# A change to a kernel

A Trainium2 kernel in raw Bass. Each change is traced through the code before it is run; then its result is given, and at the end why.

## The inputs

From the reference program:

~~~python
D_MODEL = 1024
BATCH = 1
SEQ = 512
DEPTH = 1
PLE_DIM = 256
D_RG = D_MODEL // 2
RG_BLOCKS = 8
RG_BLOCK = D_RG // RG_BLOCKS
CONV_WIDTH = 4
RG_C = 8.0
D_HG = D_MODEL // 2
HG_HEAD_DIM = 128
HG_HEADS = D_HG // HG_HEAD_DIM
HG_CHUNK = 64
D_MIX = D_RG + D_HG
D_IN = 2 * D_RG + 4 * D_HG
EPS = 1e-6
DEPTH_2 = 4
CTX_LEN = 256
GRID_W = 64
N_MIXERS = 3
N_CONV_LAYERS = (DEPTH_2 + 2) // N_MIXERS
N_RWKV_LAYERS = (DEPTH_2 + 1) // N_MIXERS
N_ATTN_LAYERS = DEPTH_2 // N_MIXERS
CONV_WIDTH_2 = 31
RWKV_HEAD = 64
RWKV_HEADS = D_MODEL // RWKV_HEAD
DECAY_LORA = 64
ICLR_LORA = 64
ATTN_HEAD = 128
ATTN_Q_HEADS = D_MODEL // 64
ATTN_KV_HEADS = ATTN_Q_HEADS // 2
ATTN_GROUP = ATTN_Q_HEADS // ATTN_KV_HEADS
ATTN_QW = ATTN_Q_HEADS * ATTN_HEAD
ATTN_KVW = ATTN_KV_HEADS * ATTN_HEAD
Q_BLOCK = 128
ROPE_THETA = 10000.0
AXIS_DIM = ATTN_HEAD // 2
NORM_EPS = 1e-6
LN_EPS = 1e-5
GN_EPS = 64e-5
_drawn_inputs = setup_inputs
def setup_inputs(seed=0):
    out = dict(first_inputs(seed))
    for name, value in second_inputs(seed + 1).items():
        if name != "x":
            out[name + "_2"] = value
    return out
def setup_inputs(seed=0):
    import zlib
    import numpy as np
    out = dict(_drawn_inputs(seed))
    spreads = {}
    factors = {'conv_b': 2.735,
     'rg_ba': 8.0,
     'rg_bx': 6.442,
     'hg_lb': 8.0,
     'ple_norm_w': 2.824,
     'b_ple_gate': 2.79,
     'norm_g_2': 2.88,
     'conv_db_2': 4.808,
     'conv_ln_g_2': 5.447,
     'conv_ln_b_2': 6.332,
     'rwkv_w1_2': 8.0,
     'rwkv_w2_2': 8.0,
     'rwkv_a0_2': 3.354,
     'rwkv_a1_2': 2.955,
     'rwkv_a2_2': 2.873,
     'rwkv_ln_g_2': 8.0,
     'rwkv_ln_b_2': 8.0,
     'attn_q_g_2': 8.0,
     'attn_k_g_2': 8.0,
     'final_g_2': 2.864}
    for name, (base, spread) in spreads.items():
        noise = np.random.default_rng([zlib.crc32(name.encode()), seed]).standard_normal(out[name].shape)
        drawn = base * np.exp(spread * noise) if base else spread * noise
        out[name] = jnp.asarray(drawn.astype(out[name].dtype))
    for name, factor in factors.items():
        out[name] = (out[name] * factor).astype(out[name].dtype)
    return out
~~~

## The kernel

This version passes the check below. Parts that the changes do not touch are left out, as marked.

~~~python
from contextlib import ExitStack
import numpy as np
import concourse.bass as bass
from concourse import mybir
P = 128
D = 1024
DT = D // P
TX, TC = 512, 256
TT = TX + TC
CH = 64
NCX, NCC = TX // CH, TC // CH
NSTEP = NCX + NCC
# ... lines 13 to 180 left out
def two_blocks(nc, xT, pT, ctxT, vectors, consts, rope, weights, outT):
# ... lines 182 to 190 left out
    with ctx:
        X = ap(sb("stream", [P, DT, TT]))
# ... lines 193 to 199 left out
        TINY = ap(sb("tiny", [P, 128]))
# ... lines 201 to 219 left out
        def C(name, k=0, n=None):
            a = CT[name][0] + k
            return CON[:, a:a + (CT[name][1] if n is None else n)]
# ... lines 223 to 269 left out
        def vtt(o, a, b, op=ALU.mult):
            return nc.vector.tensor_tensor(o, a, b, op)
        def vts(o, a, s1, s2=None, op0=ALU.mult, op1=None):
            if s2 is None:
# ... lines 274 to 338 left out
        def tile_product(pe, o, width, area=None, start=True, stop=True, fresh=None, used=None, mods=(0, (), 0), behind=None):
# ... lines 340 to 344 left out
            Hh, Hl = (PARTS["H"][:, e] for e in range(2)) if area is None else area
            for k in range(DT):
                if fresh is not None:
# ... lines 348 to 351 left out
                if used is not None and k < DT - 1:
# ... lines 353 to 355 left out
                if behind is not None and behind[0] == k:
                    behind[1](pe)
            last.then_inc(blocks_done, 1)
        def split_tiles(src, width, limit, area=None):
            base = next_use("split", len(src))
            Hh, Hl = (PARTS["H"][:, e] for e in range(2)) if area is None else area
# ... lines 362 to 404 left out
        class Sums:
            def __init__(self, width, sq, acc, finished, psum=None, source=lambda m: X[:, m, :]):
                self.width, self.sq, self.acc, self.finished, self.source = width, sq, acc, finished, source
                self.psum = RSTD if psum is None else psum
# ... lines 409 to 427 left out
        def layer_input(layer, T_, width, limit, more_gain=None):
# ... lines 429 to 432 left out
            def vector(v):
                mod_gain(layer, len(halves))
                if more_gain is not None:
# ... lines 436 to 451 left out
        weight_parts("one")
# ... lines 453 to 456 left out
        e_ready, e_asked = sem("e_ready"), sem("e_asked")
# ... lines 458 to 486 left out
        with nc.Block() as block:
            @block.sync
            def _(sp):
# ... lines 490 to 497 left out
                sp.wait_ge(e_ready, 2)
# ... lines 499 to 588 left out
            def _(v):
# ... lines 590 to 613 left out
                def small_vectors():
# ... lines 615 to 621 left out
                    v.wait_ge(e_ready, 2)
                    E_ = TINY[:, 56:60]
                    dlink(vts(t2, E_, 2.0, None, ALU.add))
                    dlink(nc.vector.reciprocal(t2, t2))
                    dlink(vtt(t2, t2, E_))
# ... lines 627 to 643 left out
                v.wait_ge(e_ready, 3)
# ... lines 645 to 702 left out
            def _(a):
# ... lines 704 to 741 left out
                act(TINY[:, 56:60], t1, ACT.Exp, scale=-1.0).then_inc(e_ready, 1)
                act(TINY[:, 60:68], TINY[:, 48:56], ACT.Exp).then_inc(e_ready, 1)
# ... lines 744 to 753 left out
                act(RSTD[:, 0:TX], RSTD[:, 0:TX], ACT.Exp, scale=-0.5).then_inc(e_ready, 1)
# ... lines 755 to 807 left out
        def plain_split(src, width, ready=None):
            def high(a, base, base_low):
                for k, x_ in enumerate(src):
                    if ready is not None:
# ... lines 812 to 818 left out
        def add_products(stage, width, gate, ahead=2, split=None, mods=(), sums=None, bring=None, stream=None, splits_first=False):
# ... lines 820 to 825 left out
            with nc.Block() as block:
                @block.sync
                def _(sp):
                    if bring is not None:
# ... lines 830 to 872 left out
                def _(v):
# ... lines 874 to 879 left out
                    for m in range(DT):
                        if stream is not None:
                            v.wait_ge(*stream(m))
                        v.wait_ge(blocks_done, PSTART[stage] + m + 1)
                        for a, b, c in halves:
                            p = PS[:, (m % 2) * 1024 + a:(m % 2) * 1024 + b]
                            if gate is None:
# ... lines 887 to 913 left out
        with nc.Block() as block:
# ... lines 915 to 953 left out
            def _(a):
# ... lines 955 to 979 left out
                act(R1, S1_, ACT.Exp, scale=-0.5).then_inc(e_ready, 1)
                a.wait_ge(e_asked, 2)
                alink(act(RSTD, RSTD, ACT.Ln, scale=1.0 / D, bias=EPSC[EPS]))
                act(RSTD, RSTD, ACT.Exp, scale=-0.5).then_inc(e_ready, 1)
            @block.vector
            def _(v):
# ... lines 986 to 1019 left out
                v.wait_ge(e_ready, 4)
# ... lines 1021 to 1023 left out
                v.wait_ge(e_ready, 5)
# ... lines 1025 to 1279 left out
        XX = take(DT, TT)
# ... lines 1281 to 1306 left out
        in_loaded = [sem(f"in_loaded{q}") for q in range(8)]
        first_v = [s for s in seq if s[0] != "lora"].index(("v", 2, 0)) + 1
        with nc.Block() as block:
            @block.sync
            def _(sp):
# ... lines 1312 to 1317 left out
                for q in (4, 5, 1, 6, 7, 0, 2):
                    sp.dma_start(X[:, q, :], rwkv_dram[0, q]).then_inc(in_loaded[q], 16)
# ... lines 1320 to 1323 left out
            def _(v):
                def lerp(mu, k):
                    for a, b, c in HALF:
                        stt(LF[:, k, a:b], XX[:, k, a:b], V("rwkv_mu_2", mu * DT + k),
# ... lines 1328 to 1334 left out
                def neighbours(k):
                    v.wait_ge(in_hi, base_shifted + 4 * k + 2)
                    for a, b, c in HALF:
                        n, o = b - a, hoff[c]
                        dve_chain.inc(vtt(XX[:, k, a:b], HP[:, k, o - 1:o - 1 + n], HP[:, k, o + 1:o + 1 + n], ALU.add))
                def first_mix(k):
                    v.wait_ge(in_hi, base_shifted + 4 * k + 4)
                    for j, (a, b, c) in enumerate(HALF):
                        v.wait_ge(dve_chain.sem, dve_chain.base + dve_chain.n - 1 + j)
                        stt(LF[:, k, a:b], XX[:, k, a:b], HALFMU[:, k:k + 1], LF[:, k, a:b], ALU.mult, ALU.add).then_inc(l_ready, 1)
                def differences():
                    for k in range(DT):
                        for a, b, c in HALF:
                            n, o = b - a, hoff[c]
                            dve_chain.inc(stt(XX[:, k, a:b], XX[:, k, a:b], 0.5, HP[:, k, o:o + n], ALU.mult, ALU.subtract))
# ... lines 1350 to 1476 left out
        HALFC = NSTEP // 2
        NLV = 5
        NCHAIN = NSTEP - 2
        XX = take(8, HALFC, 2, 2, CH)
# ... lines 1481 to 1488 left out
        OS, KK, RS, C_, E_, D_, KF, B0, BON, RT, YT, CM = (take(TT) for _ in range(12))
# ... lines 1490 to 1492 left out
        def bk_plane(w):
            return w % 3
# ... lines 1495 to 1498 left out
        IN = X.rearrange("p k t -> p (k t)").rearrange("p (q t) -> p q t", q=8)
        DECAY = float(np.exp(-0.5))
        HS = (slice(0, 64), slice(64, 128))
        NUNIT = 2 * NPAIR
        def chunk3(t):
            return t.rearrange("p (n t) -> p n t", t=CH)
        def pair4(t):
            return t.rearrange("p (j s t) -> p j s t", s=2, t=CH)
# ... lines 1507 to 1545 left out
        FIRST, LAST = -1, NUNIT + 3
# ... lines 1547 to 1549 left out
        for p in range(FIRST, LAST):
            for name, e in FILLS:
                w = fill_unit(name, p)
                if w is not None:
# ... lines 1554 to 1573 left out
        (t_done, t_copied, ob_done, q_done, pq_ready, n_masked, chain_done, state_ready, scanned, e_ready, d_ready,
         kf_ready, kt_ready, bk_ready, b0_ready, a_ready, r_ready, kk_squared, kk_root, kk_ready, bon_added, bon_scaled, bon_ready,
         rt_ready, y_ready, y_out, setup_done, ebc_ready) = (sem(n) for n in (
             "t_done", "t_copied", "ob_done", "q_done", "pq_ready", "n_masked", "chain_done", "state_ready", "scanned",
             "e_ready", "d_ready", "kf_ready", "kt_ready", "bk_ready", "b0_ready", "a_ready", "r_ready", "kk_squared", "kk_root",
             "kk_ready", "bon_added", "bon_scaled", "bon_ready", "rt_ready", "y_ready", "y_out", "setup_done",
# ... lines 1580 to 1582 left out
        def at(job, name, p, *args):
            w = fill_unit(name, p)
            return job(w, *args) if w is not None else None
        def scan_tensor(pe):
# ... lines 1587 to 1594 left out
            def values(i, e):
                pe.wait_ge(in_loaded[2], 16 * (i + 1))
                turned("VT", lambda i, j: IN[:, 2, j * P:j * P + P])(i, e)
            b_turned = turned("BT", lambda w, j: XX[:, bk_plane(w), j, 0, :, :].rearrange("p h t -> p (h t)"))
            k_turned = turned("KT", lambda w, j: XX[:, bk_plane(w), j, 1, :, :].rearrange("p h t -> p (h t)"))
# ... lines 1600 to 1636 left out
            def products(w, jj):
                if jj == 0:
                    pe.wait_ge(bk_ready, 2 * (w + 1))
# ... lines 1640 to 1645 left out
                for j in range(2):
                    for x in range(2):
                        for par in range(2):
                            for h in range(2):
                                last = mm(o[h][HS[par], j, x, :], XX[HS[h], bk_plane(w), 2 * jj + j, x, par, :],
# ... lines 1651 to 1653 left out
            def first_inverse(w):
# ... lines 1655 to 1657 left out
                for j in range(HALFC):
                    for par in range(2):
                        for h in range(2):
                            last = mm(o[h][HS[par], j, :], AR[w % 3][HS[h], 2 * j + par, 0, :], XX[HS[h], bk_plane(w), j, 0, par, :])
# ... lines 1662 to 1686 left out
            def a_values(w):
# ... lines 1688 to 1694 left out
                for j in range(HALFC):
                    for h in range(2):
                        for par in range(2):
                            last = mm(o[par][HS[h], j, :], XX[HS[par], aa_plane(w), j, 1, h, :], VT_[w // 2 % 2][HS[par], 2 * j + h, :])
# ... lines 1699 to 1716 left out
            def m_and_r(w, k):
# ... lines 1718 to 1726 left out
                b, g = bk_plane(w), rr_plane(w)
                for j in range(3):
                    for h in range(2):
                        for par in range(2):
                            last = mm(o[par][HS[h], j, :, :], AW[w % 2][HS[par], 2 * (3 * k + j) + h, 0, :], XX[HS[par], b:g + 1:g - b, 3 * k + j, 0, h, :])
                            if (j, h) == (2, 1):
                                last.then_inc(*done_inc("MR", w, 2 * k + par))
            def own_values(w):
# ... lines 1735 to 1739 left out
                for j in range(HALFC):
                    for h in range(2):
                        for par in range(2):
                            mm(o[par][HS[h], j, :], XX[HS[par], bk_plane(w), j, 0, h, :], AW[w % 2][HS[par], 2 * j + h, 1, :], True, False)
                        for par in range(2):
                            last = mm(o[par][HS[h], j, :], XX[HS[par], bk_plane(w), j, 1, h, :], VT_[w // 2 % 2][HS[par], 2 * j + h, :], False, True)
# ... lines 1746 to 1759 left out
            def outputs(w):
# ... lines 1761 to 1765 left out
                for j in range(HALFC):
                    for h in range(2):
                        for par in range(2):
                            mm(o[par][HS[h], j, :], AW[w % 2][HS[par], 2 * j + h, 1, :], XX[HS[par], rr_plane(w), j, 0, h, :], j == 0, False)
                        for par in range(2):
                            last = mm(o[par][HS[h], j, :], VT_[w // 2 % 2][HS[par], 2 * j + h, :], XX[HS[par], rr_plane(w), j, 1, h, :], False, False)
# ... lines 1772 to 1784 left out
            for p in range(FIRST, LAST):
# ... lines 1786 to 1841 left out
        def scan_vector(v):
            XXM = XX.rearrange("p v j x s t -> p v (j x) s t")
# ... lines 1844 to 1852 left out
            def decayed_r(w):
                v.wait_ge(in_loaded[0], 16 * (w // 2 + 1))
                v.wait_ge(d_ready, w + 1)
                if w >= 3:
                    for par in range(2):
                        v.wait_ge(*done_at("O", w - 3, par))
                vtt(AR[w % 3][:, :, 1, :], chunk3(IN[:, 0, :]), chunk3(D_)).then_inc(r_ready, 1)
            def cumulate(w):
                d, i = w % 2, w // 2
                o = 1 if d == 0 else -1
                v.wait_ge(in_loaded[4 + d], 16 * (i + 1))
                if w > 0:
                    v.wait_ge(d_ready, w)
                    v.wait_ge(e_ready, w)
                nc.vector.tensor_tensor_scan(C_[:, ::o], CM, IN[:, 4 + d, ::o], 0.0, ALU.mult, ALU.add).then_inc(scanned, 1)
            def normal_kk(i):
                v.wait_ge(kk_root, i + 1)
                if i > 0:
                    v.wait_ge(b0_ready, 2 * i)
                    v.wait_ge(a_ready, 2 * i)
                stt(KK, IN[:, 1, :], V("rwkv_k_k_2", i), RS, ALU.mult, ALU.mult).then_inc(kk_ready, 1)
            def decayed_a(w):
                d = w % 2
                v.wait_ge(d_ready, w + 1)
                v.wait_ge(kk_ready, w // 2 + 1)
                A = AR[w % 3][:, :, 0, :]
                into, source = (slice(1, CH), slice(0, CH - 1)) if d == 0 else (slice(0, CH - 1), slice(1, CH))
                edge, last = (slice(0, 1), slice(CH - 1, CH)) if d == 0 else (slice(CH - 1, CH), slice(0, 1))
                nc.vector.tensor_copy(EBC[w % 4].rearrange("p (n o) -> p n o", o=1), chunk3(D_)[:, :, last]).then_inc(ebc_ready, 1)
                vts(A[:, :, edge], chunk3(KK)[:, :, edge], -1.0)
                stt(A[:, :, into], chunk3(KK)[:, :, into], -1.0, chunk3(D_)[:, :, source], ALU.mult, ALU.mult).then_inc(a_ready, 1)
            def bonus_values(i, e):
                v.wait_ge(*done_at("BO", i, e))
                vtt(BONV[i % 3][:, cols(e)], PS[:, fill_bank("BO", i, e) * 512:fill_bank("BO", i, e) * 512 + HALFC * CH],
                    IN[:, 2, cols(e)]).then_inc(*read_inc("BO", i, e))
            def k_turned(w, e):
                v.wait_ge(*done_at("KT", w, e))
                o = PS[:, fill_bank("KT", w, e) * 512:fill_bank("KT", w, e) * 512 + 3 * P].rearrange("p (j s t) -> p j s t", j=3, s=2)
                nc.vector.tensor_copy(XX[:, bk_plane(w), 3 * e:3 * e + 3, 1, :, :], o).then_inc(*read_inc("KT", w, e))
            def m_and_r_plus(w, k):
                for par in range(2):
                    v.wait_ge(*done_at("MR", w, 2 * k + par))
                    if k == 1 and par == 0:
                        v.wait_ge(r_ready, w + 1)
                    o = bank32(fill_bank("MR", w, 2 * k + par))
                    chunks = slice(6 * k + par, 6 * k + 6, 2)
                    R_ = AR[w % 3][:, chunks, 1, :]
                    vtt(MT[:, chunks, :], o[:, :, 0, :], identb[:, 0:3, :], ALU.add)
                    vtt(R_, o[:, :, 1, :], R_, ALU.add).then_inc(*read_inc("MR", w, 2 * k + par))
            def decayed_values(w):
                v.wait_ge(ebc_ready, w + 1)
                for par in range(2):
                    v.wait_ge(*done_at("NP", w, par))
                    eb = EBC[w % 4][:, par::2].rearrange("p (n o) -> p n o", o=1).broadcast_to([P, HALFC, CH])
                    vtt(NE[:, par::2, :], bank3(fill_bank("NP", w, par)), eb).then_inc(*read_inc("NP", w, par))
            def next_state(w, st):
                u = chunk_of(w % 2, st)
                v.wait_ge(chain_done, NCHAIN * w + st)
                v.wait_ge(*read_at("NP", w, u % 2))
                stt(NE[:, u, :], S_, EBC[w % 4][:, u:u + 1], NE[:, u, :], ALU.mult, ALU.add).then_inc(state_ready, 1)
            def mask_products(w, jj):
                for h in range(2):
                    v.wait_ge(*done_at("G", w, 2 * jj + h))
                    if w >= 2 and jj == 0:
                        v.wait_ge(n_masked, level(w - 2, NLV - 1, 1))
                    m = C("wkv_mask", w % 2 * P, P).rearrange("p (y o t) -> p y o t", y=2, o=1).broadcast_to([P, 2, 4, CH])
                    b = fill_bank("G", w, 2 * jj + h)
                    o = PS[:, b * 512:b * 512 + 512].rearrange("p (z y t) -> p y z t", z=4, y=2)
                    a, r = aa_plane(w), rr_plane(w)
                    vtt(XXM[:, a:r + 1:r - a, 4 * jj:4 * jj + 4, h, :], o, m).then_inc(*read_inc("G", w, 2 * jj + h))
            def inverse_update(w, lv):
                for h in range(2):
                    n = level(w, lv, h)
                    v.wait_ge(q_done, n)
                    if lv == 0:
                        v.wait_ge(p_started, 2 * (w + 1))
                    else:
                        v.wait_ge(pq_ready, n - 2)
                    pq = PQ[w % 2][:, h::2, :]
                    vtt(pq, bank3(h), pq, ALU.add).then_inc(pq_ready, 1)
            def p_start(w):
                for h in range(2):
                    v.wait_ge(*done_at("A", w, h))
                    vtt(PQ[w % 2][:, h::2, :], bank3(fill_bank("A", w, h)), first_mask(w % 2)).then_inc(*read_inc("A", w, h))
            def p_diagonal(w):
                for h in range(2):
                    v.wait_ge(*read_at("A", w, h))
                    vtt(PQ[w % 2][:, h::2, :], PQ[w % 2][:, h::2, :], identb, ALU.add).then_inc(p_started, 1)
            def normal_out(i):
                v.wait_ge(rt_ready, i + 1)
                dlink(vtt(YT, YT, RT))
            def finish_out(i):
                for e in range(2):
                    v.wait_ge(*read_at("BO", i, e))
                dlink(stt(YT, YT, V("rwkv_ln_g_2", i), BONV[i % 3], ALU.mult, ALU.add))
                v.wait_ge(in_loaded[3], 16 * (i + 1))
                stt(YT, YT, V("rwkv_ln_b_2", i), IN[:, 3, :], ALU.add, ALU.mult).then_inc(y_ready, 1)
            def add_output(w, e):
                v.wait_ge(*done_at("O", w, e))
# ... lines 1952 to 1965 stand in the diff
                    m_and_r_plus(w3, 1)
                    decayed_values(w3)
                if two:
                    inverse_update(w2, 1)
                if three:
                    m_and_r_plus(w3, 0)
                    next_state(w3, 1)
                if two:
                    k_turned(w2, 0)
                    k_turned(w2, 1)
                if three:
                    next_state(w3, 2)
                if one:
                    mask_products(w1, 0)
                if three:
                    next_state(w3, 3)
                if two:
                    inverse_update(w2, 2)
                if one:
                    mask_products(w1, 1)
                if three:
                    next_state(w3, 4)
                    next_state(w3, 5)
                if one:
                    mask_products(w1, 2)
                if three:
                    next_state(w3, 6)
                if two:
                    inverse_update(w2, 3)
                if one:
                    p_start(w1)
                if three:
                    next_state(w3, 7)
                if one:
                    p_diagonal(w1)
                if one and w1 % 2 == 1:
                    for e in range(2):
# ... lines 2003 to 2009 stand in the diff
                if two:
                    inverse_update(w2, 4)
                if three:
                    next_state(w3, 10)
                if wc < NUNIT:
                    cumulate(wc)
                if fill_unit("RC", p - 1) is not None:
                    finish_out(fill_unit("RC", p - 1))
                if fill_unit("RC", p) is not None:
                    normal_out(fill_unit("RC", p))
                if three and w3 % 2 == 1:
                    for e in range(2):
                        add_output(w3, e)
            finish_out(NPAIR - 1)
        def scan_scalar(a):
            a.preload_act_table_set(LN_EXP)
            def t_copy(w, lv, e):
                a.wait_ge(t_done, level(w, lv, e))
                act(T1[:, e::2, :], bank3(e), ACT.Copy).then_inc(t_copied, 1)
            def turned_copy(name, w, e, out):
                a.wait_ge(*done_at(name, w, e))
                o = PS[:, fill_bank(name, w, e) * 512:fill_bank(name, w, e) * 512 + 3 * P].rearrange("p (j s t) -> p j s t", j=3, s=2)
                act(out, o, ACT.Copy).then_inc(*read_inc(name, w, e))
            def b_turned(w, e):
                turned_copy("BT", w, e, XX[:, bk_plane(w), 3 * e:3 * e + 3, 0, :, :])
            def v_turned(i, e):
                turned_copy("VT", i, e, VT_[i % 2][:, half(e), :].rearrange("p (j s) t -> p j s t", s=2))
            def p_turned(lv, w, e):
                turned_copy(f"P{lv}" if lv else "PI", w, e, PT[w % 2][:, half(e), :].rearrange("p (j s) t -> p j s t", s=2))
            def a_turned(w, e):
                a.wait_ge(*done_at("AT", w, e))
                act(AW[w % 2][:, half(e), 0, :], bank3(fill_bank("AT", w, e)), ACT.Copy).then_inc(*read_inc("AT", w, e))
            def av_copy(w, e):
                a.wait_ge(*done_at("AV", w, e))
                act(AW[w % 2][:, e::2, 1, :], bank3(fill_bank("AV", w, e)), ACT.Copy).then_inc(*read_inc("AV", w, e))
            def wu_copy(w, k):
                for h in range(2):
                    a.wait_ge(*done_at("WU", w, 2 * k + h))
                for h in range(2):
                    act(AW[w % 2][:, 6 * k + h:6 * k + 6:2, :, :], bank32(fill_bank("WU", w, 2 * k + h)), ACT.Copy).then_inc(*read_inc("WU", w, 2 * k + h))
            def grown(w):
                a.wait_ge(scanned, w + 1)
                if w > 0:
                    a.wait_ge(bk_ready, 2 * w)
                act(E_, C_, ACT.Exp, scale=DECAY).then_inc(e_ready, 1)
            def decayed(w):
                if w > 0:
                    a.wait_ge(r_ready, w)
                    a.wait_ge(a_ready, w)
                act(D_, C_, ACT.Exp, scale=-DECAY).then_inc(d_ready, 1)
            def k_factor(w):
                d, i = w % 2, w // 2
                a.wait_ge(in_loaded[6 + d], 16 * (i + 1))
                if w == 0:
                    a.wait_ge(setup_done, 5)
                if w > 0:
                    a.wait_ge(bk_ready, 2 * w - 1)
                act(KF, IN[:, 6 + d, :], ACT.Identity, scale=V("rwkv_k_a_2", i), bias=OMKA[:, i:i + 1]).then_inc(kf_ready, 1)
            def kk_square(i):
                a.wait_ge(in_loaded[1], 16 * (i + 1))
                if i > 0:
                    a.wait_ge(kk_ready, i)
                act(RS, IN[:, 1, :], ACT.Square, scale=V("rwkv_k_k_2", i)).then_inc(kk_squared, 1)
            def kk_log(i, e):
                a.wait_ge(*done_at("KS", i, e))
                act(RS[:, cols(e)], PS[:, fill_bank("KS", i, e) * 512:fill_bank("KS", i, e) * 512 + HALFC * CH],
                    ACT.Ln, bias=EPSC[1e-12]).then_inc(*read_inc("KS", i, e))
            def kk_inverse_root(i):
                for e in range(2):
                    a.wait_ge(*read_at("KS", i, e))
                act(RS, RS, ACT.Exp, scale=-0.5).then_inc(kk_root, 1)
            def bonus_scale(i):
                a.wait_ge(bon_added, i + 1)
                act(BON, BON, ACT.Identity, scale=BSC[:, i:i + 1], bias=BBI[:, i:i + 1]).then_inc(bon_scaled, 1)
            def out_square(i):
                if i > 0:
                    a.wait_ge(y_out, 16 * i)
                for e in range(2):
                    a.wait_ge(*done_at("RC", i, e))
                    act(YT[:, cols(e)], PS[:, fill_bank("RC", i, e) * 512:fill_bank("RC", i, e) * 512 + HALFC * CH],
                        ACT.Copy).then_inc(*read_inc("RC", i, e))
                for e in range(2):
                    a.wait_ge(*read_at("RC", i, e))
                    act(SQ[:, cols(e)], YT[:, cols(e)], ACT.Square).then_inc(out_squared, 1)
            def out_log(i, e):
                a.wait_ge(*done_at("RS", i, e))
                if e == 0 and i > 0:
                    a.wait_ge(y_ready, i)
                act(RT[:, cols(e)], PS[:, fill_bank("RS", i, e) * 512:fill_bank("RS", i, e) * 512 + HALFC * CH],
                    ACT.Ln, scale=1.0 / CH, bias=EPSC[GN_EPS]).then_inc(*read_inc("RS", i, e))
            def out_inverse_root(i):
                for e in range(2):
                    a.wait_ge(*read_at("RS", i, e))
                act(RT, RT, ACT.Exp, scale=-0.5).then_inc(rt_ready, 1)
            def first_output(w, e):
                a.wait_ge(*done_at("O", w, e))
                act(chunk3(OS)[:, e::2, :], bank3(fill_bank("O", w, e)), ACT.Copy).then_inc(*read_inc("O", w, e))
            for p in range(FIRST, LAST):
                w1, w2, w3, wp = p, p - 1, p - 2, p + 1
                one, two, three, prep = (0 <= n < NUNIT for n in (w1, w2, w3, wp))
                new_pair = fill_unit("KS", p)
                read_pair = fill_unit("RC", p)
                even_pair = fill_unit("VT", p)
                def T(lv):
                    if two:
                        t_copy(w2, lv, 0)
                        t_copy(w2, lv, 1)
                def turned(lv):
                    if two:
                        p_turned(lv, w2, 0)
                        p_turned(lv, w2, 1)
                T(0)
                if three:
                    wu_copy(w3, 1)
                    wu_copy(w3, 0)
                turned(1)
# ... lines 2126 to 2136 stand in the diff
                    grown(wp)
                    decayed(wp)
                if two:
                    av_copy(w2, 0)
                    av_copy(w2, 1)
                turned(3)
                if even_pair is not None:
                    v_turned(even_pair, 0)
                    v_turned(even_pair, 1)
                if new_pair is not None:
                    kk_log(new_pair, 0)
                    kk_log(new_pair, 1)
                    kk_inverse_root(new_pair)
                if one and w1 % 2 == 0:
                    bonus_scale(w1 // 2)
                T(3)
                if read_pair is not None:
                    out_square(read_pair)
                turned(4)
                T(4)
                if two:
                    a_turned(w2, 0)
                    a_turned(w2, 1)
                if read_pair is not None:
                    out_log(read_pair, 0)
                    out_log(read_pair, 1)
                    out_inverse_root(read_pair)
                turned(5)
                if one:
                    p_turned(0, w1, 0)
                    p_turned(0, w1, 1)
                if three and w3 % 2 == 0:
                    for e in range(2):
                        first_output(w3, e)
        def scan_pool(gp):
            def maskb6(lv):
                return C("inv_mask", (lv + 2) * CH, CH).rearrange("p (o s t) -> p o s t", o=1, s=1).broadcast_to([P, 3, 2, CH])
            def off_blocks(w, lv):
                for e in range(2):
                    n = level(w, lv, e)
                    if lv == 0:
                        for j in range(6):
                            gp.wait_ge(*read_at("G", w, j))
                    if n > 4:
                        gp.wait_ge(t_done, level(w, lv, 1) - 4)
                    nc.gpsimd.tensor_tensor(NT[(NLV * w + lv) % 2][:, half(e), :].rearrange("p (j s) t -> p j s t", s=2), XX[:, aa_plane(w), 3 * e:3 * e + 3, 0, :, :], maskb6(lv),
                                            ALU.mult).then_inc(n_masked, 1)
            def scaled_k(w):
                gp.wait_ge(kf_ready, w + 1)
                gp.wait_ge(in_loaded[1], 16 * (w // 2 + 1))
                nc.gpsimd.tensor_tensor(KF, KF, IN[:, 1, :], ALU.mult).then_inc(kt_ready, 1)
            def grown_k(w):
                gp.wait_ge(kt_ready, w + 1)
                gp.wait_ge(e_ready, w + 1)
                if w >= 3:
                    gp.wait_ge(*done_at("NP", w - 3, 0))
                    gp.wait_ge(*done_at("MR", w - 3, 0))
                nc.gpsimd.tensor_tensor(XX[:, bk_plane(w), :, 1, :, :], pair4(KF), pair4(E_), ALU.mult).then_inc(bk_ready, 1)
            def grown_b(w):
                gp.wait_ge(kk_ready, w // 2 + 1)
                gp.wait_ge(in_loaded[6 + w % 2], 16 * (w // 2 + 1))
                gp.wait_ge(bk_ready, 2 * w + 1)
                nc.gpsimd.tensor_tensor(B0, KK, IN[:, 6 + w % 2, :], ALU.mult).then_inc(b0_ready, 1)
                gp.wait_ge(b0_ready, w + 1)
                nc.gpsimd.tensor_tensor(XX[:, bk_plane(w), :, 0, :, :], pair4(B0), pair4(E_), ALU.mult).then_inc(bk_ready, 1)
            def bonus_add(i):
                if i > 0:
                    for e in range(2):
                        gp.wait_ge(*done_at("BO", i - 1, e))
                gp.wait_ge(in_loaded[6], 16 * (i + 1))
                gp.wait_ge(in_loaded[7], 16 * (i + 1))
                nc.gpsimd.tensor_tensor(BON, IN[:, 6, :], IN[:, 7, :], ALU.add).then_inc(bon_added, 1)
            def bonus_weights(i):
                gp.wait_ge(bon_scaled, i + 1)
                plink(nc.gpsimd.tensor_tensor(BON, BON, IN[:, 1, :], ALU.mult))
                gp.wait_ge(in_loaded[0], 16 * (i + 1))
                nc.gpsimd.tensor_tensor(BON, BON, IN[:, 0, :], ALU.mult).then_inc(bon_ready, 1)
            for p in range(FIRST, LAST):
                w1, w2, wp = p, p - 1, p + 1
                one, two, prep = (0 <= n < NUNIT for n in (w1, w2, wp))
                if two:
                    off_blocks(w2, 2)
                if prep:
                    scaled_k(wp)
                if two:
                    off_blocks(w2, 3)
                if one and w1 % 2 == 0:
                    bonus_add(w1 // 2)
                if two:
# ... lines 2226 to 2231 stand in the diff
                if one:
                    off_blocks(w1, 0)
                    off_blocks(w1, 1)
        def scan_sync(sp):
            def load(q, i):
                sp.dma_start(IN[:, q, :], rwkv_dram[i, q]).then_inc(in_loaded[q], 16)
            def k_row(i):
                if i > 0:
                    sp.wait_ge(kt_ready, 2 * i)
                    sp.wait_ge(kk_ready, i)
                    sp.wait_ge(bon_ready, i)
                load(1, i)
            def a_rows(i):
                if i > 0:
                    sp.wait_ge(b0_ready, 2 * i)
                    sp.wait_ge(bon_added, i)
                load(6, i)
                load(7, i)
            def r_row(i):
                if i > 0:
                    sp.wait_ge(r_ready, 2 * i)
                    sp.wait_ge(bon_ready, i)
                load(0, i)
            def v_row(i):
                if i > 0:
                    for e in range(2):
                        sp.wait_ge(*read_at("BO", i - 1, e))
                load(2, i)
            def w_rows(i):
                if i > 0:
                    sp.wait_ge(scanned, 2 * i - 1)
                load(4, i)
                if i > 0:
                    sp.wait_ge(scanned, 2 * i)
                load(5, i)
            def gate_row(i):
                if i > 0:
                    sp.wait_ge(y_ready, i)
                load(3, i)
            def store(i):
                sp.wait_ge(y_ready, i + 1)
                sp.dma_start(y_dram[i], YT).then_inc(y_out, 16)
            w_rows(1)
            for i in range(NPAIR):
                if i + 1 < NPAIR:
                    k_row(i + 1)
                    a_rows(i + 1)
                    r_row(i + 1)
                    v_row(i + 1)
                if i + 2 < NPAIR:
                    w_rows(i + 2)
                if i > 1:
                    store(i - 2)
                if i > 0:
                    gate_row(i - 1)
            store(NPAIR - 2)
            gate_row(NPAIR - 1)
            store(NPAIR - 1)
            sp.wait_ge(y_out, 16 * NPAIR)
        with nc.Block() as block:
            @block.sync
            def _(sp):
                scan_sync(sp)
            @block.tensor
            def _(pe):
                scan_tensor(pe)
            @block.vector
            def _(v):
                scan_vector(v)
            @block.scalar
            def _(a):
                scan_scalar(a)
            @block.gpsimd
            def _(gp):
                scan_pool(gp)
        memory("rwkv_out", True)
        take = carve()
        YR = take(DT, TT)
        sq, acc = take(2, TT), take(TT)
        def bring_back(sp, base_hi):
            for k in range(DT):
                sp.dma_start(YR[:, k, :], y_dram[k]).then_inc(in_loaded[k], 16)
            for k in range(DT):
                sp.wait_ge(split_hi, base_hi + k + 1)
                sp.dma_start(X[:, k, :], x_dram[:, k * TT:(k + 1) * TT]).then_inc(in_loaded[k], 16)
        add_products("rwkvout", TT, lambda m, c: MODL[:, 1, 16 + m, c:c + 1], 2,
                     split=plain_split([YR[:, k, :] for k in range(DT)], TT, lambda k: (in_loaded[k], 16 * (NPAIR + 1))),
                     bring=bring_back, stream=lambda m: (in_loaded[m], 16 * (NPAIR + 2)), sums=([sq[:, 0, :], sq[:, 1, :]], acc), mods=[(7, 4 * 512, take(256), (2, ()), (1, 2, 4), 5, 6)])
# ... lines 2320 to 2678 left out
~~~

## The check

Each version is built for the chip and then run in the instruction-level simulator with its race detector on. The run must end, and the outputs must be finite and agree with the reference within bounds. A version can fail by a data race, a semaphore race, a deadlock, NaN or inf, wrong values, a read of memory that it has not written, or a refusal by the build. The simulator fills memory that was never written with NaN and refuses most reads of bytes that still belong to an earlier tile.

## Change 1, to the kernel above

~~~diff
--- before.py
+++ after.py
@@ -1952,14 +1952,25 @@
                 v.wait_ge(*read_at("O", w - 1, e))
                 o = chunk3(OS)[:, e::2, :]
                 vtt(o, bank3(fill_bank("O", w, e)), o, ALU.add).then_inc(*read_inc("O", w, e))
+            def first_grown_b():
+                v.wait_ge(in_loaded[6], 16)
+                v.wait_ge(kk_ready, 1)
+                vtt(B0, KK, IN[:, 6, :]).then_inc(b0_ready, 1)
+                v.wait_ge(b0_ready, 1)
+                v.wait_ge(e_ready, 1)
+                vtt(XX[:, bk_plane(0), :, 0, :, :], pair4(B0), pair4(E_)).then_inc(bk_ready, 1)
             setup()
             cumulate(0)
+            decayed_r(0)
+            normal_kk(0)
+            first_grown_b()
+            decayed_a(0)
             for p in range(FIRST, LAST):
                 w1, w2, w3, wp, wc = p, p - 1, p - 2, p + 1, p + 2
                 one, two, three, prep = (0 <= n < NUNIT for n in (w1, w2, w3, wp))
                 if two:
                     inverse_update(w2, 0)
-                if one:
+                if one and w1 > 0:
                     decayed_r(w1)
                     decayed_a(w1)
                 if three:
@@ -2003,7 +2014,7 @@
                         bonus_values(w1 // 2, e)
                 if three:
                     next_state(w3, 8)
-                if prep and wp % 2 == 0:
+                if prep and wp % 2 == 0 and wp > 0:
                     normal_kk(wp // 2)
                 if three:
                     next_state(w3, 9)
@@ -2126,11 +2137,13 @@
                 if two:
                     b_turned(w2, 0)
                     b_turned(w2, 1)
+                if p == FIRST:
+                    kk_square(0)
                 if prep:
                     k_factor(wp)
                 T(1)
                 turned(2)
-                if new_pair is not None:
+                if new_pair is not None and p > FIRST:
                     kk_square(new_pair)
                 T(2)
                 if prep:
@@ -2226,6 +2239,7 @@
                     off_blocks(w2, 4)
                 if prep:
                     grown_k(wp)
+                if prep and wp > 0:
                     grown_b(wp)
                 if one and w1 % 2 == 0:
                     bonus_weights(w1 // 2)
~~~

### Trace

1. Hunks in order.
 - Vector, new `first_grown_b()`: writes B0 and `XX[:, bk_plane(0), :, 0, :, :]`, waits on `in_loaded[6]`, `kk_ready`, `b0_ready` and `e_ready`, increments `b0_ready` and `bk_ready`.
 - Vector prologue: `decayed_r(0)`, `normal_kk(0)`, `first_grown_b()`, `decayed_a(0)` follow `cumulate(0)`; the loop call becomes `if one and w1 > 0`.
 - Vector: `normal_kk` in the loop is limited to `wp > 0`.
 - Scalar: `kk_square(0)` moves ahead of `k_factor(0)` at p = FIRST = -1; the old place is limited to `p > FIRST`.
 - GpSimd: `grown_b(wp)` is limited to `wp > 0`; `grown_k(0)` stays.

2. Legality of the new vector operations. All operands are SBUF tiles: KK, IN, B0, E_ and an XX plane. The same `pair4` views and the same plane were operands of the GpSimd tensor_tensor. VectorE takes two SBUF tensor inputs over all partitions, both starting at partition 0. No space is added. Closed.

3. Can the vector prologue block for ever? `cumulate(0)` needs only `in_loaded[4]`. `decayed_r(0)` waits `d_ready >= 1`, from `decayed(0)` on ScalarE at p = -1. Ahead of that ScalarE has `kk_square(0)` (`in_loaded[1] >= 16`), `k_factor(0)` (`in_loaded[6] >= 16` and `setup_done >= 5`), then `grown(0)` (`scanned >= 1`). Setup and cumulate precede the new wait on the vector queue. `normal_kk(0)` waits `kk_root >= 1`, which comes after `kk_log(0, e)` on ScalarE; that waits on the tensor engine's KS product of pair 0. The body of that product is left out, but its visible producer is `kk_square(0)`, now earlier. The old vector loop also ran `normal_kk(0)` at p = -1, with nothing before it there that a w1 = -1 trip executes. The printed lines show no cycle.

4. Are the inputs of `first_grown_b` complete? IN row 6: `v.wait_ge(in_loaded[6], 16)`, fed by the first load in the earlier block; the second load of row 6 waits `b0_ready >= 2`, so 16 identifies the first load. KK: `kk_ready >= 1` is on the stt that writes it. B0 is read back after `b0_ready >= 1`, which is the semaphore that the Trainium skill's VectorE page asks for between dependent VectorE operations. E_: `e_ready >= 1` comes from `grown(0)`. Closed.

5. `decayed_a(0)` and the D_ reuse. It waits `d_ready >= 1` and `kk_ready >= 1`, writes EBC[0] and AR[0], and increments `ebc_ready` and `a_ready`. `decayed(1)` waits `r_ready >= 1` and `a_ready >= 1`, both incremented by vector operations in order. `cumulate(1)` at p = -1 waits `d_ready >= 1` and `e_ready >= 1`. The loop skips w1 = 0, so each count still rises once per unit. Closed.

6. `kk_square(0)` earlier: it reads IN row 1 after `in_loaded[1] >= 16` and writes RS. `kk_log` reads the PSUM product and rewrites RS after it. Setup's body is left out, so a use of RS in it cannot be checked. At p = -1 the guard `p > FIRST` prevents a second square. Nothing printed is broken.

7. `b0_ready` now has two incrementing engines: vector for unit 0, GpSimd for units 1 onward. Could the GpSimd's increment of unit 1 meet vector's wait `b0_ready >= 1`? `grown_b(1)` first waits `bk_ready >= 3`. The third increment is `grown_k(1)`, which waits `e_ready >= 2`, from `grown(1)`, which waits `bk_ready >= 2`. That needs both unit 0 increments, so vector's B0 operation is complete. The count 2 then means both. Closed.

8. `bk_ready` before the change: GpSimd issued `grown_k(0)` giving 1, then `grown_b(0)` waited `bk_ready >= 1` and gave 2. So value 1 named `grown_k(0)`. After the change `grown_k(0)` increments from GpSimd and `first_grown_b` from vector. `grown_k(0)` waits `kt_ready >= 1` and `e_ready >= 1`; `first_grown_b` waits `in_loaded[6]`, `kk_ready`, `b0_ready` and `e_ready`. Neither waits for the other. The removed `grown_b(0)` took its `gp.wait_ge(bk_ready, 2 * w + 1)` along, and `first_grown_b` has no counterpart.

9. Who waits on odd values? The tensor engine's `products(0)` waits 2: both needed, sound. `grown(1)` waits `2 * w` = 2: sound for E_. `grown_b(1)` waits 3: sound by step 7. `k_factor(w)` waits `bk_ready, 2 * w - 1`; for w = 1 that is 1. Its purpose is that `grown_k(0)` has finished reading KF, since `k_factor(1)` executes `act(KF, IN[:, 7, :], ...)`.

10. Does another order protect KF at w = 1? ScalarE after `decayed(0)` at p = -1 runs `kk_log`, `kk_inverse_root` and any pair 0 value copy, none of which waits for `grown_k(0)`. At p = 0, `two` and `three` are false, so T, wu_copy, p_turned and b_turned are skipped and `k_factor(1)` is next among the printed calls. Its other wait is `in_loaded[7] >= 16`, already met by the first load. So the only ordering with `grown_k(0)` is `bk_ready >= 1`.

11. Concrete schedule: ScalarE finishes E_, D_ and the root; vector writes KK, B0 and the b plane, raising `bk_ready` to 1. GpSimd may still be in `scaled_k(0)` or `grown_k(0)`. `k_factor(1)` passes and overwrites KF while `grown_k(0)` reads `pair4(KF)`. In the likely timing GpSimd gets there first, since vector waits for the KS product, log and root; the wait is then met by the right increment, yet nothing makes it so. The values could therefore come out right while the semaphore remains ambiguous.

12. Later trips: `k_factor(2)` waits 3, i.e. both of unit 0 plus `grown_k(1)`, and `grown_k(1)` follows both by step 7. From unit 1 all increments come from GpSimd, with `grown_b`'s own wait ordering each pair. The ambiguity is confined to value 1. `normal_kk(1)` waits `b0_ready >= 2` and `a_ready >= 2`, sound.

13. Weighing: no deadlock or illegal operand appears. The certain fault on every schedule is that `k_factor(1)`'s wait `bk_ready >= 1` can be met by either of two unordered increments, from VectorE or GpSimd. The overwrite of KF under `grown_k(0)` is the data consequence, possible on some schedules. The forecast is a semaphore race on `bk_ready`, with a data race on KF as the second candidate.

Verdict before the run: it fails with a semaphore race (chance of passing: 6 in 100).

### Result

The version failed with a semaphore race.

~~~text
SemaphoreRace: DVE (I-21700) increments semaphore 220:bk_ready_121 from 1 to 2 and is not ordered after Activation (I-23772)'s wait for it >= 1, which can be met by Pool (I-25220) (incremented it to 1) and also by this update: on hardware the wait may pass after either.
~~~

## Trying a fix

Steps 8 to 11 found this: DVE's increment of `bk_ready_121` from 1 to 2 is `first_grown_b`, Pool's increment to 1 is `grown_k(0)`, and Activation's wait is `k_factor(1)`. The repair tried here orders DVE's increment after Pool's, as the removed `gp.wait_ge(bk_ready, 2 * w + 1)` did.

~~~diff
--- before.py
+++ after.py
@@ -1958,4 +1958,5 @@
                 vtt(B0, KK, IN[:, 6, :]).then_inc(b0_ready, 1)
                 v.wait_ge(b0_ready, 1)
+                v.wait_ge(bk_ready, 1)
                 v.wait_ge(e_ready, 1)
                 vtt(XX[:, bk_plane(0), :, 0, :, :], pair4(B0), pair4(E_)).then_inc(bk_ready, 1)
~~~

VectorE's second increment now follows the one from `grown_k(0)`, so value 1 again means that KF has been read. `grown_k(0)` needs `kf_ready`, `in_loaded[1]` and `e_ready`, whose producers need only setup and `cumulate(0)`, both ahead of the new wait, so no cycle is seen. `b0_ready` and later `bk_ready` counts stay ordered. The remaining risk is a fault on left-out lines, such as use of RS by setup before the earlier `kk_square(0)`. Chance of passing: 87 in 100.

The patched version passed the check.

The pass confirms that ordering `first_grown_b`'s plane write after `grown_k(0)` cures the fault in the simulator; the patched version was not run on a chip. Given up is the overlap of that write with `grown_k(0)`; the rest of the change stays. No other printed place needs mending. The forecast's "need only setup and `cumulate(0)`" is too narrow: `k_factor(0)` also waits for `in_loaded[6]`, and `kk_square(0)` ahead of it for `in_loaded[1]`.

## Why change 1 failed

For a wait for at least a count, an increment that it did not count is safe when it is ordered after the wait, or after the increments that the wait counted. Before the change the second increment was safe in the latter way, through `grown_b(0)`'s own wait on the same queue.

A chip could be harmed: by the code, if the vector increment lands first, `act(KF, IN[:, 6 + d, :], ...)` may overwrite KF while `grown_k(0)` still reads `pair4(KF)`. That order was not run.

The trace in hindsight. The forecast was right, and by the true cause. Step 8 decided it, with step 9 naming the wait and step 10 showing that no other wait protects KF.

Step 3 rested on the left-out KS product and step 6 on the left-out setup. The patched version's pass shows no deadlock and no race there in the simulator, which says nothing sure of a chip. The overwrite of KF in step 11 was not run; the patched version orders the two increments, so `k_factor(1)` can no longer pass before `grown_k(0)` is complete.

To carry over. When one of two increments of a shared semaphore moves to another engine, check every wait on an intermediate count, here `2 * w - 1`, and whether the wait that ordered the two increments moved with it.
